# A change to a kernel

A Trainium2 kernel in Tile for eight cores. Each change is traced through the code before it is run; then its result is given, and at the end why.

## The inputs

From the reference program:

~~~python
D_MODEL = 1024
BATCH = 1
SEQ = 256
DEPTH = 1
GRID_W = 64
D_MIX = D_MODEL
HEAD_DIM = 64
N_Q_HEADS = 8
N_KV_HEADS = 2
GQA_GROUP = N_Q_HEADS // N_KV_HEADS
ATTN_W = N_Q_HEADS * HEAD_DIM
KV_W = N_KV_HEADS * HEAD_DIM
LRU_W = D_MIX - ATTN_W
LRU_BLOCKS = 8
LRU_BW = LRU_W // LRU_BLOCKS
LRU_C = 8.0
CONV_W = 4
CONV_PAD_L = 2
ROPE_THETA = 10000.0
ROPE_HALF = HEAD_DIM // 2
Q_BLOCK = 128
N_EXPERTS = 32
TOP_K = 4
D_FF = D_MODEL
SWIGLU_ALPHA = 1.702
SWIGLU_LIMIT = 7.0
MOE_BLOCK = 256
NORM_EPS = 1e-5
IN_W = ATTN_W + 2 * KV_W + 2 * LRU_W
kernel_name = 'hybrid_attn_rglru_moe_encoder'
_drawn_inputs = setup_float32
def setup_float32(seed: int = 0) -> dict:
    key = jax.random.key(0)
    ks = jax.random.split(key, 32)
    f32 = jnp.float32
    L = DEPTH
    def nrm(k, shape, fan_in):
        return jax.random.normal(k, shape, f32) * (fan_in ** -0.5)
    def gain(k, shape):
        return 1.0 + 0.05 * jax.random.normal(k, shape, f32)
    def bias(k, shape, s=0.01):
        return s * jax.random.normal(k, shape, f32)
    u = jax.random.uniform(ks[10], (L, 2, LRU_W), f32, minval=0.9, maxval=0.999)
    sgm = u ** (1.0 / LRU_C)
    lru_lam = jnp.log(sgm) - jnp.log1p(-sgm)
    return {
        'x': jax.random.normal(ks[0], (BATCH, SEQ, D_MODEL), f32),
        'norm1_g': gain(ks[1], (L, D_MODEL)),
        'w_in': nrm(ks[2], (L, D_MODEL, IN_W), D_MODEL),
        'q_norm_g': gain(ks[3], (L, HEAD_DIM)),
        'k_norm_g': gain(ks[4], (L, HEAD_DIM)),
        'conv_w': nrm(ks[5], (L, CONV_W, LRU_W), CONV_W),
        'conv_b': bias(ks[6], (L, LRU_W)),
        'lru_wa': nrm(ks[7], (L, 2, LRU_BLOCKS, LRU_BW, LRU_BW), LRU_BW),
        'lru_ba': bias(ks[8], (L, 2, LRU_W), 0.1),
        'lru_wi': nrm(ks[9], (L, 2, LRU_BLOCKS, LRU_BW, LRU_BW), LRU_BW),
        'lru_bi': bias(ks[11], (L, 2, LRU_W), 0.1),
        'lru_lam': lru_lam,
        'attn_out_g': gain(ks[12], (L, ATTN_W)),
        'lru_out_g': gain(ks[13], (L, LRU_W)),
        'w_out': nrm(ks[14], (L, D_MIX, D_MODEL), D_MIX),
        'norm2_g': gain(ks[15], (L, D_MODEL)),
        'w_router': nrm(ks[16], (L, D_MODEL, N_EXPERTS), D_MODEL),
        'b_router': bias(ks[17], (L, N_EXPERTS)),
        'w_gate': nrm(ks[18], (L, N_EXPERTS, D_MODEL, D_FF), D_MODEL),
        'b_gate': bias(ks[19], (L, N_EXPERTS, D_FF)),
        'w_up': nrm(ks[20], (L, N_EXPERTS, D_MODEL, D_FF), D_MODEL),
        'b_up': bias(ks[21], (L, N_EXPERTS, D_FF)),
        'w_down': nrm(ks[22], (L, N_EXPERTS, D_FF, D_MODEL), D_FF),
        'b_down': bias(ks[23], (L, N_EXPERTS, D_MODEL)),
        'final_g': gain(ks[24], (D_MODEL,)),
    }
def setup_float32(seed=0):
    import zlib
    import numpy as np
    out = dict(_drawn_inputs(seed))
    spreads = {}
    factors = {'b_gate': 8.0, 'b_up': 23.963, 'b_down': 8.0}
    for name, (base, spread) in spreads.items():
        noise = np.random.default_rng([zlib.crc32(name.encode()), seed]).standard_normal(out[name].shape)
        drawn = base * np.exp(spread * noise) if base else spread * noise
        out[name] = __import__('jax').numpy.asarray(drawn.astype(out[name].dtype))
    for name, factor in factors.items():
        out[name] = (out[name] * factor).astype(out[name].dtype)
    return out
def setup_inputs():
    return {k: jnp.asarray(v).astype(jnp.bfloat16) for k, v in setup_float32(0).items()}
~~~

## The kernel

This version passes the check below.

~~~python
import math
import numpy as np
import ml_dtypes
import concourse.bass as bass
from concourse import mybir
BF = mybir.dt.bfloat16
FH = mybir.dt.float16
F32 = mybir.dt.float32
ALU = mybir.AluOpType
ACT = mybir.ActivationFunctionType
AX = mybir.AxisListType
GROUPS = [list(range(8))]
CAP = 128
RING = 50
OUTST = 4
def input_shard_spec():
    c = ("core_a", "core_b", "hbm")
    return {
        "conv_w": (None, None, c),
        "conv_b": (None, c),
        "lru_wa": (None, None, c, None, None),
        "lru_wi": (None, None, c, None, None),
        "lru_ba": (None, None, c),
        "lru_bi": (None, None, c),
        "lru_lam": (None, None, c),
        "attn_out_g": (None, c),
        "lru_out_g": (None, c),
        "w_out": (None, None, c),
        "w_router": (None, c, None),
        "w_gate": (None, c, None, None),
        "b_gate": (None, c, None),
        "w_up": (None, c, None, None),
        "b_up": (None, c, None),
        "w_down": (None, c, None, None),
        "b_down": (None, c, None),
    }
def _consts():
    bf = ml_dtypes.bfloat16
    d = np.arange(64)
    t = np.arange(256)
    inv = 10000.0 ** (-(np.arange(16, dtype=np.float64)) / 16)
    pos = np.where(d[:, None] < 32, (t // 64)[None, :], (t % 64)[None, :])
    ang = pos * inv[d % 16][:, None]
    cs = np.concatenate([np.cos(ang), np.sin(ang)], 1).astype(np.float32)
    p = np.arange(128)
    rot = np.zeros((128, 128))
    for m in range(128):
        if m % 32 < 16:
            rot[m + 16, m] = -1.0
        else:
            rot[m - 16, m] = 1.0
    blk64 = (p[:, None] // 64 == p[None, :] // 64) * 1.0
    b4 = (p[:, None] % 64 // 2 == p[None, :] % 64 // 2) * 1.0
    utri = (p[:, None] < p[None, :]) * 1.0
    iota1 = np.tile(np.arange(1, 129)[None, :], (128, 1)) * 1.0
    sel2 = np.stack([p < 64, p >= 64], 1) * 1.0
    ind = np.zeros((128, 512))
    for j in range(4):
        ind[j, j * 128:(j + 1) * 128] = 1.0
    ind[4, :] = 1.0
    cb = np.concatenate([rot, blk64, sel2, utri, iota1, b4], 1).astype(bf)
    return np.eye(128).astype(bf), cs, cb, ind[0:5].astype(bf)
def kernel(tc, ins, outs):
    nc = tc.nc
    out = outs[0]
    id_np, cs_np, cb_np, in_np = _consts()
    id_d = nc.inline_tensor(id_np, name="const_ident")
    cs_d = nc.inline_tensor(cs_np, name="const_rope")
    in_d = nc.inline_tensor(in_np, name="const_ind")
    cb_d = nc.inline_tensor(cb_np, name="const_tab")
    pid = nc.partition_id()
    kvh = pid // 4
    V, S, G, T = nc.vector, nc.scalar, nc.gpsimd, nc.tensor
    EACT = mybir.EngineType.Activation
    def rsqrt(dst, src, scale, bias, post=0.0):
        S.activation(dst, src, ACT.Ln, scale=scale, bias=bias)
        S.activation(dst, dst, ACT.Exp, scale=-0.5, bias=post)
    with tc.sbuf_pool(name="const", bufs=1) as cp, tc.sbuf_pool(name="wring", bufs=RING) as wp, \
            tc.sbuf_pool(name="work", bufs=1) as sp:
        sync, act, pool = nc.sync, nc.scalar, nc.gpsimd
        eps = cp.tile([128, 4], F32, name="eps")
        V.memset(eps[:, 0:1], 1e-5)
        V.memset(eps[:, 1:2], 1e-30)
        V.memset(eps[0:64, 2:3], math.log(0.125))
        V.memset(eps[64:128, 2:3], 0.0)
        V.memset(eps[:, 3:4], 1e-6)
        ones = cp.tile([128, 128], BF, name="ones")
        V.memset(ones[:], 1.0)
        xn = sp.tile([128, 2, 1024], BF, name="xn")
        win = sp.tile([128, 8, 384], BF, name="win")
        wsrc = ins["w_in"][0].rearrange("(k p) n -> p k n", p=128)
        def load_win(o, base, idx):
            sync.dma_start(out=win[:, :, o:o + 64], in_=wsrc[:, :, bass.ds(idx * 64 + base, 64)])
        for c in range(2):
            sync.dma_start(out=xn[:, c, :], in_=ins["x"][0, c * 128:(c + 1) * 128, :])
        load_win(0, 0, pid)
        load_win(64, 512, kvh)
        load_win(128, 768, pid)
        load_win(256, 1280, pid)
        load_win(320, 640, kvh)
        g1r = sp.tile([8, 128], BF, name="g1r")
        act.dma_start(out=g1r[:], in_=ins["norm1_g"][0, :].rearrange("(k p) -> k p", p=128))
        ident = cp.tile([128, 128], BF, name="ident")
        act.dma_start(out=ident[:], in_=id_d[:, :])
        cb = cp.tile([128, cb_np.shape[1]], BF, name="cb")
        act.dma_start(out=cb[:], in_=cb_d[:, :])
        rot, blk64 = cb[:, 0:128], cb[:, 128:256]
        sel2 = cb[:, 256:258]
        utri, iota1, b4 = [cb[:, 258 + i * 128:386 + i * 128] for i in range(3)]
        ind5t = cp.tile([128, 512], BF, name="ind5")
        G.memset(ind5t[:], 0.0)
        ind5 = ind5t[:]
        Ra = sp.tile([8, 128], BF, name="Ra")
        Rb = sp.tile([3, 128], BF, name="Rb")
        g2r = sp.tile([8, 128], BF, name="g2r")
        pool.dma_start(out=Ra[0:4, 0:64], in_=ins["conv_w"][0])
        pool.dma_start(out=Ra[4:5, 0:64], in_=ins["conv_b"][0:1, :])
        for row, k in ((5, "lru_lam"), (6, "lru_ba"), (7, "lru_bi")):
            pool.dma_start(out=Ra[row:row + 1, :], in_=ins[k][0].flatten().unsqueeze(0))
        pool.dma_start(out=Rb[0:1, 0:64], in_=ins["q_norm_g"][0:1, :])
        pool.dma_start(out=Rb[0:1, 64:128], in_=ins["k_norm_g"][0:1, :])
        lw = sp.tile([64, 2, 2, 64], BF, name="lw")
        pool.dma_start(out=lw[:, 0, :, :], in_=ins["lru_wa"][0, :, 0].rearrange("d i j -> i d j"))
        pool.dma_start(out=lw[:, 1, :, :], in_=ins["lru_wi"][0, :, 0].rearrange("d i j -> i d j"))
        cs = sp.tile([128, 2, 256], F32, name="cs")
        pool.dma_start(out=cs[0:64, :, :], in_=cs_d[:, :].rearrange("p (a t) -> p a t", a=2))
        pool.dma_start(out=Rb[1:2, 0:64], in_=ins["lru_out_g"][0:1, :])
        pool.dma_start(out=Rb[1:2, 64:128], in_=ins["attn_out_g"][0:1, :])
        pool.dma_start(out=Rb[2:3, :], in_=ins["norm2_g"][0:1, bass.ds(pid * 128, 128)])
        wo = sp.tile([128, 8, 128], BF, name="wo")
        for h in range(2):
            sync.dma_start(out=wo[64 * (1 - h):64 * (1 - h) + 64, :, :],
                           in_=ins["w_out"][0, 512 * h:512 * h + 512, :].rearrange("(r p) n -> p r n", p=64))
        xs = sp.tile([128, 2, 128], BF, name="xs")
        sync.dma_start(out=xs[:], in_=ins["x"][0].rearrange("(p c) n -> p c n", c=2)[:, :, bass.ds(pid * 128, 128)])
        wrb = sp.tile([128, 32], BF, name="wrb")
        sync.dma_start(out=wrb[:], in_=ins["w_router"][0])
        brb = sp.tile([128, 32], BF, name="brb")
        sync.dma_start(out=brb[:], in_=ins["b_router"][0, :].partition_broadcast(128))
        sync.dma_start(out=g2r[:], in_=ins["norm2_g"][0, :].rearrange("(k p) -> k p", p=128))
        gfb = sp.tile([128, 256], BF, name="gfb")
        bgu = sp.tile([128, 4, 3, 2, 128], BF, name="bgu")
        V.memset(bgu[:], 0.0)
        V.memset(bgu[0:5, :, 1, :, :], 1.0)
        bdn = sp.tile([1, 1024], BF, name="bdn")
        wt = {}
        hist = []
        def load_small(dst, src):
            return lambda: sync.dma_start(out=dst, in_=src)
        fg = ins["final_g"]
        small = [load_small(ind5t[0:5, :], in_d[:, :]), load_small(bdn[:], ins["b_down"][0, 3:4, :])]
        for i, kk in enumerate(("b_gate", "b_up", "b_down")):
            for hf in range(2):
                small.append(load_small(bgu[0:4, :, i, hf, :], ins[kk][0].rearrange("e (h j f) -> h j e f", h=2, j=4)[hf]))
        for hf in range(2):
            small.append(load_small(gfb[hf * 64:hf * 64 + 64, :],
                                    bass.AP(fg.tensor if isinstance(fg, bass.AP) else fg, hf * 512,
                                            [[0, 32], [256, 2], [1, 256]])))
        def load_w(dst, src, outst=OUTST):
            d = sync.dma_start(out=dst, in_=src)
            if len(hist) >= outst:
                tc.add_manual_dep(d.ins, hist[-outst].ins.name,
                                  mybir.DependencyInfo(mybir.DependencyClass.Sync, mybir.DependencyReason.DATA))
            hist.append(d)
        order = [(0, "w_gate"), (0, "w_up")]
        for e in range(1, 4):
            order += [(e, "w_gate"), (e - 1, "w_down"), (e, "w_up")]
        order.append((3, "w_down"))
        for e, k in order:
            if True:
                for j in range(8):
                    w = wp.tile([128, 1024], BF, name="wt", tag="wt")
                    wt[e, k, j] = w
                    if e < 3 or k != "w_down":
                        load_w(w[:], ins[k][0, e, 128 * j:128 * j + 128, :])
                        if len(hist) > 4 and small:
                            small.pop(0)()
        for hf in range(2):
            for j in range(8):
                load_w(wt[3, "w_down", j][:, hf * 512:hf * 512 + 512],
                       ins["w_down"][0, 3, 128 * j:128 * j + 128, hf * 512:hf * 512 + 512], 7)
        ev1f = sp.tile([128, 8, 132], F32, name="ev1f")
        ev1 = ev1f[:].bitcast(FH)
        ev2f = sp.tile([128, 8, 194], F32, name="ev2f")
        ev2 = ev2f[:].bitcast(BF)
        ev3 = sp.tile([128, 8, 256], BF, name="ev3")
        ev4 = sp.tile([128, 8, 256], BF, name="ev4")
        def xchg(dst, src, kind, stream=None):
            with tc.collective(replica_groups=GROUPS, shared_outs=[dst], sems=1, stream=stream or dst.name) as cc:
                (r,) = cc.sems
                inc = cc.remote_dma_broadcast_einops(dst, src, remote_sem=r, **kind)
                cc.wait_inc(r, inc, acquire=[dst])
        hi, lo = slice(64, 128), slice(0, 64)
        ET = mybir.EngineType
        with tc.psum_pool(name="ps1", bufs=1) as pp, tc.sbuf_pool(name="p1", bufs=1) as q:
            man = tc.manual_schedule(engines={ET.PE, ET.Activation, ET.DVE, ET.Pool})
            man.__enter__()
            S.preload_act_table_set("natural_log_exp_and_others")
            up = q.tile([128, 260], FH, name="up")
            V.memset(up[:], 0.0)
            junk = q.tile([128, 1024], BF, name="junk")
            junk2 = q.tile([128, 1024], BF, name="junk2")
            ss1 = q.tile([128, 2], F32, name="ss1")
            r1n = q.tile([128, 2], F32, name="r1n")
            xs16 = q.tile([128, 2, 1024], FH, name="xs16")
            ident16 = cp.tile([128, 128], FH, name="ident16")
            identf = cp.tile([128, 128], F32, name="identf")
            S.activation(junk[:], xn[:, 0, :], ACT.Square, accum_out=ss1[:, 0:1])
            rsqrt(r1n[:, 0:1], ss1[:, 0:1], 1.0 / 1024, eps[:, 0:1])
            V.tensor_copy(ident16[:], ident[:])
            V.scalar_tensor_tensor(junk2[:], xn[:, 1, :], 1.0, xn[:, 1, :], ALU.mult, ALU.mult, accum_out=ss1[:, 1:2])
            rsqrt(r1n[:, 1:2], ss1[:, 1:2], 1.0 / 1024, eps[:, 0:1])
            V.tensor_scalar_mul(xs16[:, 0, :], xn[:, 0, :], r1n[:, 0:1])
            prm = pp.tile([128, 32], F32, name="prm", tag="b7")
            T.matmul(prm[:, 0:8], g1r[:], ident[0:8, 0:8], start=True, stop=True)
            g1 = q.tile([128, 8], F32, name="g1")
            V.tensor_copy(g1[:], prm[:, 0:8])
            V.tensor_scalar_mul(xs16[:, 1, :], xn[:, 1, :], r1n[:, 1:2])
            xT = q.tile([128, 8, 256], FH, name="xT")
            tps = [pp.tile([128, 4, 256], FH, name=f"tp{hb}", tag=f"b{hb}") for hb in range(2)]
            for c in range(2):
                for k in range(8):
                    T.transpose(tps[k % 2][:, k // 2, c * 128:(c + 1) * 128], xs16[:, c, k * 128:(k + 1) * 128], ident16[:])
            for k in range(8):
                if k % 2:
                    S.activation(xT[:, k, :], tps[1][:, k // 2, :], ACT.Copy, scale=g1[:, k:k + 1])
                else:
                    V.tensor_scalar_mul(xT[:, k, :], tps[0][:, k // 2, :], g1[:, k:k + 1])
            V.tensor_copy(Ra[0:5, 64:128], Ra[0:5, 0:64])
            G.tensor_copy(win[:, :, 192:256], win[:, :, 128:192])
            hX = pp.tile([128, 256], F32, name="hX", tag="b3")
            hA = pp.tile([128, 256], F32, name="hA", tag="b4")
            hG = pp.tile([64, 256], F32, name="hG", tag="b5")
            hV = pp.tile([128, 2, 64], F32, name="hV", tag="b6")
            T.matmul(prm[:, 8:16], Ra[:], ident[0:8, 0:8], start=True, stop=True)
            for k in range(8):
                T.matmul(hA[:], win[:, k, 0:128], xT[:, k, :], start=(k == 0), stop=(k == 7))
            T.matmul(prm[:, 16:17], Rb[0:1, :], ident[0:1, 0:1], start=True, stop=True)
            for k in range(8):
                T.matmul(hX[:], win[:, k, 128:256], xT[:, k, :], start=(k == 0), stop=(k == 7))
            pa = q.tile([128, 8], F32, name="pa")
            V.tensor_copy(pa[:], prm[:, 8:16])
            dgw = q.tile([128, 4, 128], BF, name="dgw")
            G.tensor_tensor(dgw[:], ident[:].unsqueeze(1).broadcast_to([128, 4, 128]),
                            pa[:, 0:4].unsqueeze(2).broadcast_to([128, 4, 128]), ALU.mult)
            sa = q.tile([128, 2], F32, name="sa")
            S.activation(sa[:, 0:1], pa[:, 5:6], ACT.Abs)
            S.activation(sa[:, 0:1], sa[:, 0:1], ACT.Exp, scale=-1.0)
            S.activation(sa[:, 0:1], sa[:, 0:1], ACT.Ln, bias=1.0)
            pq = q.tile([128, 1], F32, name="pq")
            V.tensor_copy(pq[:], prm[:, 16:17])
            qg = q.tile([128, 256], FH, name="qg")
            V.tensor_scalar_mul(qg[:], hA[:], pq[:])
            sqk = q.tile([128, 256], BF, name="sqk")
            S.activation(sqk[:], hA[:], ACT.Square)
            nrm = pp.tile([128, 256], F32, name="nrm", tag="b7")
            T.matmul(nrm[:], blk64, sqk[:], start=True, stop=True)
            rq = pp.tile([128, 256], F32, name="rq", tag="b2")
            T.matmul(rq[:], rot, qg[:], start=True, stop=True)
            fac = q.tile([128, 256], F32, name="fac")
            rsqrt(fac[:], nrm[:], 1.0 / 64, eps[:, 3:4], eps[:, 2:3])
            G.tensor_copy(cs[hi, 0, :], cs[lo, 0, :])
            t1 = q.tile([128, 256], F32, name="t1")
            G.tensor_mul(t1[:], qg[:], cs[:, 0, :])
            G.tensor_copy(cs[hi, 1, :], cs[lo, 1, :])
            spl = q.tile([128, 4], F32, name="spl")
            bah = q.tile([128, 2], F32, name="bah")
            G.tensor_scalar_mul(bah[:], pa[:, 6:8], 0.5)
            G.tensor_scalar(sa[:, 1:2], pa[:, 5:6], -1.0, 0.0, ALU.mult, ALU.max)
            G.tensor_add(spl[:, 0:1], sa[:, 0:1], sa[:, 1:2])
            G.tensor_scalar_mul(spl[:, 1:2], spl[:, 0:1], -4.0)
            G.tensor_scalar_mul(spl[:, 2:3], spl[:, 0:1], 4.0)
            S.preload_act_table_set("exp_and_others")
            V.tensor_copy(up[:, 2:258], hX[:])
            xcp = pp.tile([128, 256], F32, name="xcp", tag="b0")
            for j in range(4):
                T.matmul(xcp[:], dgw[:, j, :], up[:, j:j + 256], start=(j == 0), stop=(j == 3))
            for k in range(8):
                T.matmul(hG[:], win[:, k, 256:320], xT[:, k, :], start=(k == 0), stop=(k == 7))
            xcb = q.tile([64, 256], FH, name="xcb")
            V.tensor_scalar_add(xcb[:], xcp[lo, :], pa[lo, 4:5])
            rp = pp.tile([128, 256], F32, name="rp", tag="b1")
            ip = pp.tile([128, 256], F32, name="ip", tag="b3")
            T.matmul(rp[:], lw[:, 0, :, :].rearrange("p a b -> p (a b)"), xcb[:], start=True, stop=True)
            T.matmul(ip[:], lw[:, 1, :, :].rearrange("p a b -> p (a b)"), xcb[:], start=True, stop=True)
            t2 = q.tile([128, 256], F32, name="t2")
            V.tensor_mul(t2[:], rq[:], cs[:, 1, :])
            V.tensor_add(t2[:], t2[:], t1[:])
            qr = q.tile([64, 256], FH, name="qr")
            kr = q.tile([64, 256], FH, name="kr")
            V.tensor_mul(qr[:], t2[lo, :], fac[lo, :])
            V.tensor_mul(kr[:], t2[hi, :], fac[hi, :])
            gt = q.tile([64, 256], F32, name="gt")
            V.tensor_copy(gt[:], hG[:])
            gx = q.tile([64, 256], F32, name="gx")
            G.tensor_mul(gx[:], gt[:], gt[:])
            G.tensor_scalar(gx[:], gx[:], 0.044715, 1.0, ALU.mult, ALU.add)
            G.tensor_mul(gx[:], gx[:], gt[:])
            thr_ = q.tile([128, 256], F32, name="thr_")
            S.activation(thr_[:], rp[:], ACT.Tanh, scale=0.5, bias=bah[:, 0:1])
            tz = q.tile([128, 256], F32, name="tz")
            S.activation(tz[:], thr_[:], ACT.Tanh, scale=spl[:, 2:3], bias=spl[:, 2:3])
            thi = q.tile([128, 256], F32, name="thi")
            S.activation(thi[:], ip[:], ACT.Tanh, scale=0.5, bias=bah[:, 1:2])
            sm = q.tile([128, 2], F32, name="sm")
            pes, scs = [], []
            nm = q.tile([128, 2], F32, name="nm")
            for c in range(2):
                sc = pp.tile([128, 256], F32, name=f"sc{c}", tag=("b4", "b7")[c])
                scs.append(sc)
                T.matmul(sc[:], qr[:, c * 128:(c + 1) * 128], kr[:], start=True, stop=True)
                V.tensor_reduce(nm[:, c:c + 1], sc[:], AX.X, ALU.max, negate=True)
            for c in range(2):
                for k in range(8):
                    T.matmul(hV[:, c, :], xT[:, k, c * 128:(c + 1) * 128], win[:, k, 320:384],
                             start=(k == 0), stop=(k == 7))
            xc = q.tile([128, 256], F32, name="xc")
            V.tensor_scalar_add(xc[:], xcp[:], pa[:, 4:5])
            den = q.tile([128, 256], F32, name="den")
            V.scalar_tensor_tensor(den[:], tz[:], 1.0, tz[:], ALU.add, ALU.mult)
            av = q.tile([128, 256], F32, name="av")
            S.activation(gx[:], gx[:], ACT.Tanh, scale=0.7978845608028654)
            S.preload_act_table_set("natural_log_exp_and_others")
            S.activation(den[:], den[:], ACT.Ln, bias=eps[:, 1:2])
            S.activation(den[:], den[:], ACT.Exp, scale=-0.5)
            S.activation(av[:], thr_[:], ACT.Exp, scale=spl[:, 1:2], bias=spl[:, 1:2])
            for c in range(2):
                pe = q.tile([128, 256], FH, name=f"pe{c}")
                pes.append(pe)
                S.activation(pe[:], scs[c][:], ACT.Exp, bias=nm[:, c:c + 1], accum_out=sm[:, c:c + 1])
            xi = q.tile([128, 256], F32, name="xi")
            V.scalar_tensor_tensor(xi[:], thi[:], 1.0, xc[:], ALU.add, ALU.mult)
            V.scalar_tensor_tensor(xi[:], xi[:], 0.7071067811865476, tz[:], ALU.mult, ALU.mult)
            vs = q.tile([128, 2, 64], FH, name="vs")
            V.tensor_copy(vs[:], hV[:])
            V.scalar_tensor_tensor(gx[:], gx[:], 1.0, gt[:], ALU.add, ALU.mult)
            V.tensor_mul(xi[:], xi[:], den[:])
            hs = q.tile([128, 256], F32, name="hs")
            V.tensor_tensor_scan(hs[lo, :], av[lo, :], xi[lo, :], 0.0, ALU.mult, ALU.add)
            V.reciprocal(sm[:], sm[:])
            pT = pp.tile([128, 2, 256], FH, name="pT", tag="b5")
            pTs = q.tile([128, 2, 256], FH, name="pTs")
            for c in range(2):
                V.tensor_scalar_mul(pes[c][:], pes[c][:], sm[:, c:c + 1])
                for s2 in range(2):
                    T.transpose(pT[:, s2, c * 128:(c + 1) * 128], pes[c][:, s2 * 128:(s2 + 1) * 128], ident16[:])
            V.tensor_tensor_scan(hs[hi, ::-1], av[hi, ::-1], xi[hi, ::-1], 0.0, ALU.mult, ALU.add)
            S.copy(pTs[:], pT[:])
            at = pp.tile([64, 256], F32, name="at", tag="b0")
            for s2 in range(2):
                T.matmul(at[:], vs[:, s2, :], pTs[:, s2, :], start=(s2 == 0), stop=(s2 == 1))
            prb = pp.tile([128, 2], F32, name="prb", tag="b1")
            T.matmul(prb[:], Rb[0:3, :], ident[0:3, 1:3], start=True, stop=True)
            pb = q.tile([128, 2], F32, name="pb")
            S.copy(pb[:], prb[:])
            pay1f = q.tile([128, 132], F32, name="pay1f")
            pay1 = pay1f[:].bitcast(FH)
            sq = q.tile([128, 256], BF, name="sq")
            hsum = q.tile([64, 256], F32, name="hsum")
            V.tensor_add(hsum[:], hs[hi, :], hs[lo, :])
            lru = q.tile([64, 256], F32, name="lru")
            V.scalar_tensor_tensor(lru[:], hsum[:], 0.5, gx[:], ALU.mult, ALU.mult)
            V.tensor_scalar_mul(pay1[lo, 0:256], lru[:], pb[lo, 0:1])
            S.activation(sq[hi, :], at[:], ACT.Square)
            S.activation(sq[lo, :], lru[:], ACT.Square)
            V.tensor_scalar_mul(pay1[hi, 0:256], at[:], pb[hi, 0:1])
            ssp = pp.tile([128, 4], F32, name="ssp", tag="b2")
            for c in range(2):
                T.matmul(ssp[:, 2 * c:2 * c + 2], sq[:, c::2], sel2, start=True, stop=True)
            V.tensor_copy(pay1f[:, 128:132], ssp[:])
            xchg(ev1f[:], pay1f[:], dict(repeat="R p f -> S p R f"))
            wr16 = q.tile([128, 32], FH, name="wr16")
            V.tensor_scalar_mul(wr16[:], wrb[:], pb[:, 1:2])
            xsp = pp.tile([128, 2, 128], BF, name="xsp", tag="b6")
            for c in range(2):
                T.transpose(xsp[:, c, :], xs[:, c, :], ident[:])
            xsT = q.tile([128, 2, 128], BF, name="xsT")
            V.tensor_copy(xsT[:], xsp[:])
            wop = pp.tile([128, 8, 128], BF, name="wop", tag="b1")
            for r in range(8):
                T.transpose(wop[:, r, :], wo[:, r, :], ident[:])
            woT = q.tile([128, 8, 128], BF, name="woT")
            S.copy(woT[:, 0:4, :], wop[:, 0:4, :])
            V.tensor_copy(woT[:, 4:8, :], wop[:, 4:8, :])
            xlp = pp.tile([128, 2, 32], F32, name="xlp", tag="b5")
            for c in range(2):
                T.matmul(xlp[:, c, :], xsT[:, c, :], wr16[:], start=True, stop=True)
            wrp = pp.tile([128, 8, 32], F32, name="wrp", tag="b0")
            for r in range(8):
                T.matmul(wrp[:, r, :], woT[:, r, :], wr16[:], start=True, stop=True)
            xlg = q.tile([128, 2, 32], F32, name="xlg")
            V.tensor_copy(xlg[:], xlp[:])
            wor = q.tile([128, 8, 32], FH, name="wor")
            V.tensor_copy(wor[:], wrp[:])
            g2p = pp.tile([128, 8], F32, name="g2p", tag="b2")
            T.matmul(g2p[:], g2r[:], ident[0:8, 0:8], start=True, stop=True)
            g2 = sp.tile([128, 8], F32, name="g2")
            S.copy(g2[:], g2p[:])
            V.tensor_copy(identf[:], ident[:])
            ssr = q.tile([128, 4], F32, name="ssr")
            V.tensor_reduce(ssr[:], ev1f[:, :, 128:132].rearrange("p r f -> p f r"), AX.X, ALU.add)
            ral = q.tile([128, 4], F32, name="ral")
            rsqrt(ral[:], ssr[:], 1.0 / 512, eps[:, 0:1])
            psL = pp.tile([128, 2, 128], F32, name="psL", tag="b3")
            psA = pp.tile([128, 2, 128], F32, name="psA", tag="b4")
            lgL = pp.tile([128, 2, 32], F32, name="lgL", tag="b6")
            lgA = pp.tile([128, 2, 32], F32, name="lgA", tag="b7")
            for c in range(2):
                for r in range(8):
                    T.matmul(psL[:, c, :], ev1[lo, r, c:256:2], wo[lo, r, :], start=(r == 0), stop=(r == 7))
                    T.matmul(psA[:, c, :], ev1[hi, r, c:256:2], wo[hi, r, :], start=(r == 0), stop=(r == 7))
            for c in range(2):
                for r in range(8):
                    T.matmul(lgL[:, c, :], ev1[lo, r, c:256:2], wor[lo, r, :], start=(r == 0), stop=(r == 7))
                    T.matmul(lgA[:, c, :], ev1[hi, r, c:256:2], wor[hi, r, :], start=(r == 0), stop=(r == 7))
            x2 = q.tile([128, 2, 128], F32, name="x2")
            pay2f = q.tile([128, 194], F32, name="pay2f")
            pay2 = pay2f[:].bitcast(BF)
            for c in range(2):
                V.scalar_tensor_tensor(x2[:, c, :], psL[:, c, :], ral[:, 2 * c:2 * c + 1], xs[:, c, :], ALU.mult, ALU.add)
                V.scalar_tensor_tensor(pay2[:, c * 128:(c + 1) * 128], psA[:, c, :], ral[:, 2 * c + 1:2 * c + 2],
                                       x2[:, c, :], ALU.mult, ALU.add)
                S.activation(junk[:, 0:128], pay2[:, c * 128:(c + 1) * 128], ACT.Square, accum_out=pay2f[:, 192 + c:193 + c])
            for c in range(2):
                V.scalar_tensor_tensor(xlg[:, c, :], lgL[:, c, :], ral[:, 2 * c:2 * c + 1], xlg[:, c, :], ALU.mult, ALU.add)
                V.scalar_tensor_tensor(pay2f[:, 128 + 32 * c:160 + 32 * c], lgA[:, c, :], ral[:, 2 * c + 1:2 * c + 2],
                                       xlg[:, c, :], ALU.mult, ALU.add)
            xchg(ev2f[:], pay2f[:], dict(repeat="R p f -> S p R f"))
            man.__exit__(None, None, None)
        with tc.psum_pool(name="ps2", bufs=1) as pp, tc.sbuf_pool(name="moe", bufs=2) as q, \
                tc.sbuf_pool(name="rt", bufs=1) as rt:
            B = {}
            for tag in ("gu00", "gu01", "gu10", "gu11", "m1", "m0", "y0", "y1"):
                B[tag] = pp.tile([128, 512], F32, name=tag, tag=tag)
                V.memset(B[tag][:], 0.0)
            def b4d(tag):
                return B[tag][:].rearrange("p (a b) -> p a b", a=4)
            def bbf(tag):
                return B[tag][:].bitcast(BF)
            lgs = rt.tile([128, 66], F32, name="lgs")
            V.tensor_reduce(lgs[:], ev2f[:, :, 128:194].rearrange("p r f -> p f r"), AX.X, ALU.add)
            r2 = rt.tile([128, 2], F32, name="r2")
            rsqrt(r2[:], lgs[:, 64:66], 1.0 / 1024, eps[:, 0:1])
            lg = rt.tile([128, 2, 32], F32, name="lg")
            m8 = rt.tile([128, 2, 8], F32, name="m8")
            nmx = rt.tile([128, 2], F32, name="nmx")
            ex = rt.tile([128, 2, 32], F32, name="ex")
            em = rt.tile([128, 2, 32], F32, name="em")
            sme = rt.tile([128, 2], F32, name="sme")
            gts = rt.tile([128, 2, 4], F32, name="gts")
            mk = rt.tile([128, 2, 4], BF, name="mk")
            for c in range(2):
                V.scalar_tensor_tensor(lg[:, c, :], lgs[:, 32 * c:32 * c + 32], r2[:, c:c + 1], brb[:], ALU.mult, ALU.add)
                V.max(m8[:, c, :], lg[:, c, :])
                V.tensor_scalar(mk[:, c, :], lg[:, c, bass.ds(pid * 4, 4)], m8[:, c, 3:4], None, ALU.is_ge)
            pos = B["m0"][:, 0:8].rearrange("p (c e) -> p c e", c=2)
            T.matmul(pos[:, 0, :], utri, mk[:, 0, :], start=True, stop=True)
            T.matmul(pos[:, 1, :], utri, mk[:, 1, :], start=True, stop=False)
            T.matmul(pos[:, 1, :], ones[:], mk[:, 0, :], start=False, stop=True)
            cntp = B["m1"][0:1, 0:4]
            for c in range(2):
                T.matmul(cntp, ones[:, 0:1], mk[:, c, :], start=(c == 0), stop=(c == 1))
            cnt = rt.tile([1, 4], mybir.dt.int32, name="cnt")
            V.tensor_scalar(cnt[:], cntp, 1.0, float(CAP), ALU.max, ALU.min)
            pm = rt.tile([128, 2, 4], F32, name="pm")
            V.scalar_tensor_tensor(pm[:], pos, 1.0, mk[:], ALU.add, ALU.mult)
            Pm = rt.tile([128, 4, 2, CAP], BF, name="Pm")
            for e in range(4):
                for c in range(2):
                    V.tensor_scalar(Pm[:, e, c, :], iota1, pm[:, c, e:e + 1], r2[:, c:c + 1], ALU.is_equal, ALU.mult)
            V.tensor_scalar_mul(nmx[:], m8[:, :, 0], -1.0)
            for c in range(2):
                S.activation(ex[:, c, :], lg[:, c, :], ACT.Exp, bias=nmx[:, c:c + 1])
                V.scalar_tensor_tensor(em[:, c, :], lg[:, c, :], m8[:, c, 3:4], ex[:, c, :], ALU.is_ge, ALU.mult,
                                       accum_out=sme[:, c:c + 1])
            V.reciprocal(sme[:], sme[:])
            for c in range(2):
                V.tensor_scalar_mul(gts[:, c, :], em[:, c, bass.ds(pid * 4, 4)], sme[:, c:c + 1])
            Pg = rt.tile([128, 4, 2, CAP], BF, name="Pg")
            for e in range(4):
                for c in range(2):
                    G.tensor_scalar(Pg[:, e, c, :], iota1, pm[:, c, e:e + 1], gts[:, c, e:e + 1], ALU.is_equal, ALU.mult)
            PgT = rt.tile([128, 4, 2, 128], BF, name="PgT")
            send = [rt.tile([128, 2, 512], BF, name=f"send{h}") for h in range(2)]
            ident8 = rt.tile([128, 128], BF, name="ident8")
            G.tensor_scalar_mul(ident8[:], ident[:], 0.125)
            man2 = tc.manual_schedule(engines={ET.PE, ET.Activation})
            man2.__enter__()
            reg1, reg2 = {}, {}
            def load_count(e):
                n = T.value_load(cnt[0:1, e:e + 1], min_val=1, max_val=CAP)
                reg1[e], reg2[e] = T.shape_register(2 * e), T.shape_register(2 * e + 1)
                T.move_shape([reg1[e], reg2[e]], [[(1, n)], [(1, n), (CAP, 4)]])
            yTs, xgs, gus, ggs, sgs, hs_, yss = {}, {}, {}, {}, {}, {}, {}
            def gather(e):
                xg = xgs[e] = rt.tile([128, 8, CAP], BF, name=f"xg{e}")
                for hb in range(2):
                    pg_ = b4d(f"m{hb}")
                    for kk in range(4):
                        k = hb * 4 + kk
                        for c in range(2):
                            if e == 0:
                                T.matmul(pg_[:, kk, :], ev2[:, k, c * 128:(c + 1) * 128], Pm[:, e, c, :],
                                         start=(c == 0), stop=(c == 1))
                            else:
                                T.matmul(pg_[:, kk, :].shape_from_register(reg1[e]), ev2[:, k, c * 128:(c + 1) * 128],
                                         Pm[:, e, c, :].shape_from_register(reg1[e]),
                                         start=(c == 0), stop=(c == 1))
                    V.tensor_tensor(xg[:, 4 * hb:4 * hb + 4, :], pg_,
                                    g2[:, 4 * hb:4 * hb + 4].unsqueeze(2).broadcast_to([128, 4, CAP]), ALU.mult)
            def proj(e, i):
                kn = ("w_gate", "w_up")[i]
                ps = [b4d(f"gu{i}{hf}") for hf in range(2)]
                for hf in range(2):
                    T.matmul(ps[hf].shape_from_register(reg2[e]), bgu[:, e, i, hf, :],
                             ind5.rearrange("p (a b) -> p a b", a=4).shape_from_register(reg2[e]),
                             start=True, stop=False, skip_group_check=True)
                for k in range(8):
                    for hf in range(2):
                        for fc in range(4):
                            f = hf * 4 + fc
                            T.matmul(ps[hf][:, fc, :].shape_from_register(reg1[e]), wt[e, kn, k][:, f * 128:(f + 1) * 128],
                                     xgs[e][:, k, :].shape_from_register(reg1[e]),
                                     start=False, stop=(k == 7), skip_group_check=True)
                gus[e, i] = ps
                for hf in range(2):
                    if i == 0:
                        gg = ggs[e, hf] = q.tile([128, 4, CAP], BF, name=f"gg{hf}")
                        V.tensor_scalar_min(gg[:], ps[hf], 7.0)
                        sg = sgs[e, hf] = q.tile([128, 4, CAP], BF, name=f"sg{hf}")
                        S.activation(sg[:], gg[:], ACT.Sigmoid, scale=1.702)
                        V.tensor_mul(sg[:], sg[:], gg[:])
                    else:
                        if hf == 0:
                            hs_[e] = q.tile([128, 8, CAP], BF, name="h")
                        uu = ggs[e, hf]
                        V.tensor_scalar(uu[:], ps[hf], 8.0, -6.0, ALU.min, ALU.max)
                        V.tensor_mul(hs_[e][:, hf * 4:hf * 4 + 4, :], uu[:], sgs[e, hf][:])
            def down_a(e):
                yT = yTs[e] = q.tile([128, 8, CAP], BF, name="yT")
                ps = [b4d(f"y{hf}") for hf in range(2)]
                for hf in range(2):
                    T.matmul(ps[hf].shape_from_register(reg2[e]), bgu[:, e, 2, hf, :],
                             ind5.rearrange("p (a b) -> p a b", a=4).shape_from_register(reg2[e]),
                             start=True, stop=False, skip_group_check=True)
                for k in range(8):
                    for hf in range(2):
                        for dc in range(4):
                            d = (hf * 4 + dc) * 128
                            T.matmul(ps[hf][:, dc, :].shape_from_register(reg1[e]), wt[e, "w_down", k][:, d:d + 128],
                                     hs_[e][:, k, :].shape_from_register(reg1[e]), start=False, stop=(k == 7),
                                     skip_group_check=True)
                S.copy(yT[:, 0:4, :], ps[0])
                V.tensor_copy(yT[:, 4:8, :], ps[1])
            def down_b(e):
                ys = yss[e] = rt.tile([128, 1024], BF, name=f"ys{e}")
                yt = bbf("y0")
                for dc in range(8):
                    T.transpose(yt[:, dc * 128:dc * 128 + 128], yTs[e][:, dc, :], ident[:])
                S.copy(ys[:, 0:512], yt[:, 0:512])
                V.tensor_copy(ys[:, 512:1024], yt[:, 512:1024])
            def gates_t():
                for e in range(4):
                    pt_ = bbf(f"m{e % 2}")[:, 0:256].rearrange("p (c t) -> p c t", c=2)
                    for c in range(2):
                        T.transpose(pt_[:, c, :], Pg[:, e, c, :], ident[:])
                    S.copy(PgT[:, e, :, :], pt_)
            ys = rt.tile([128, 1024], BF, name="ys3")
            ss3 = rt.tile([128, 1], F32, name="ss3")
            jk = rt.tile([128, 256], BF, name="jk")
            cms, y = {}, {}
            def comb(hf, part):
                b = hf * 512
                for c in range(2):
                    if part == 0:
                        tag = f"m{c}" if hf == 0 else f"gu0{c}"
                        cm = cms[hf, c] = B[tag]
                        T.matmul(cm[:], ident8[:], ev2[:, 4 * hf:4 * hf + 4, c * 128:(c + 1) * 128], start=True, stop=False)
                    for e in ((0, 1), (2,))[part]:
                        T.matmul(cms[hf, c][:], PgT[:, e, c, :], yss[e][:, b:b + 512], start=False, stop=False)
            def last(hf):
                for c in range(2):
                    T.matmul(cms[hf, c][:], PgT[:, 3, c, :], ys[:, hf * 512:hf * 512 + 512], start=False, stop=True)
                S.copy(send[hf][:, 0, :], cms[hf, 0][:])
                V.tensor_copy(send[hf][:, 1, :], cms[hf, 1][:])
            def a2a(hf):
                hh = slice(hf * 64, hf * 64 + 64)
                xchg(ev3[hh], send[hf][:].rearrange("p c (q f) -> p (c q) f", q=2),
                     dict(rearrange="R (S a) b c -> S (a b) R c", sizes=dict(a=16)), stream=f"a2a{hf}")
            def reduce(hf):
                hh = slice(hf * 64, hf * 64 + 64)
                for r in range(8):
                    T.matmul(x3p[hh, :], ident[hh, hh], ev3[hh, r, :], start=(r == 0), stop=(r == 7))
                S.activation(jk[hh, :], x3p[hh, :], ACT.Square, accum_out=ss3[hh, :])
            ybank = {0: ("y1", "gu10"), 1: ("y0", "gu11")}
            def down3_bias(hf):
                for i in range(2):
                    b = hf * 512 + i * 256
                    y[hf, i] = B[ybank[hf][i]][:, 0:256]
                    T.matmul(y[hf, i], ones[0:1, :], bdn[:, b:b + 256], start=True, stop=False)
            def down3(hf, k0, k1):
                for k in range(k0, k1):
                    for i in range(2):
                        b = hf * 512 + i * 256
                        T.matmul(y[hf, i], hs_[3][:, k, :], wt[3, "w_down", k][:, b:b + 256],
                                 start=False, stop=(k == 7))
                if k1 == 8:
                    b = hf * 512
                    S.copy(ys[:, b:b + 256], y[hf, 0])
                    V.tensor_copy(ys[:, b + 256:b + 512], y[hf, 1])
            gather(0)
            load_count(0)
            proj(0, 0)
            load_count(1)
            gather(1)
            proj(0, 1)
            load_count(2)
            gather(2)
            proj(1, 0)
            down_a(0)
            gates_t()
            proj(1, 1)
            down_b(0)
            load_count(3)
            gather(3)
            proj(2, 0)
            down_a(1)
            proj(2, 1)
            down_b(1)
            comb(0, 0)
            proj(3, 0)
            comb(1, 0)
            down_a(2)
            proj(3, 1)
            down_b(2)
            down3_bias(0)
            comb(0, 1)
            comb(1, 1)
            down3(0, 0, 8)
            down3_bias(1)
            down3(1, 0, 4)
            last(0)
            a2a(0)
            down3(1, 4, 8)
            last(1)
            S.preload_act_table_set("natural_log_exp_and_others")
            a2a(1)
            x3p = B["m0"][:, 0:256]
            reduce(0)
            reduce(1)
            b4f = rt.tile([128, 128], F32, name="b4f")
            G.tensor_copy(b4f[:], b4)
            s3p = B["m1"][:, 0:1]
            T.matmul(s3p, b4f[:], ss3[:], start=True, stop=True)
            r3 = rt.tile([128, 1], F32, name="r3")
            rsqrt(r3[:], s3p, 1.0 / 1024, eps[:, 0:1])
            man2.__exit__(None, None, None)
            pay4 = rt.tile([128, 256], BF, name="pay4")
            V.scalar_tensor_tensor(pay4[:], x3p, r3[:], gfb[:], ALU.mult, ALU.mult)
            xchg(ev4[:], pay4[:], dict(repeat="R p f -> S p R f"))
            ov = out[0].rearrange("(r t) (h q f) -> h q t r f", r=8, h=2, q=2)
            for hf in range(2):
                for qq in range(2):
                    (sync, act)[qq].dma_start(out=ov[hf, qq], in_=ev4[hf * 64 + qq:hf * 64 + 64:2, :, :])
~~~

## The check

Each version is built for the chip and then run in the instruction-level simulator with its race detector on. The run must end, and the outputs must be finite and agree with the reference within bounds. A version can fail by a data race, a semaphore race, a deadlock, NaN or inf, wrong values, a read of memory that it has not written, or a refusal by the build. The simulator fills memory that was never written with NaN and refuses most reads of bytes that still belong to an earlier tile. Tile gives a tile its slot at its first write; tiles of one tag take their slots in the order in which the code first writes them, while other ready work may be reordered; a deadlock over slots is found when the kernel is built.

## Change 1, to the kernel above

~~~diff
--- before.py
+++ after.py
@@ -50,7 +50,8 @@
         else:
             rot[m - 16, m] = 1.0
     blk64 = (p[:, None] // 64 == p[None, :] // 64) * 1.0
-    b4 = (p[:, None] % 64 // 2 == p[None, :] % 64 // 2) * 1.0
+    b4 = (p[:, None] // 4 == p[None, :] // 4) * 1.0
+    perm = (p[:, None] % 64 // 2 * 4 + p[:, None] // 64 * 2 + p[:, None] % 2 == p[None, :]) * 1.0
     utri = (p[:, None] < p[None, :]) * 1.0
     iota1 = np.tile(np.arange(1, 129)[None, :], (128, 1)) * 1.0
     sel2 = np.stack([p < 64, p >= 64], 1) * 1.0
@@ -58,7 +59,7 @@
     for j in range(4):
         ind[j, j * 128:(j + 1) * 128] = 1.0
     ind[4, :] = 1.0
-    cb = np.concatenate([rot, blk64, sel2, utri, iota1, b4], 1).astype(bf)
+    cb = np.concatenate([rot, blk64, sel2, utri, iota1, b4, perm], 1).astype(bf)
     return np.eye(128).astype(bf), cs, cb, ind[0:5].astype(bf)
 def kernel(tc, ins, outs):
     nc = tc.nc
@@ -106,7 +107,7 @@
         act.dma_start(out=cb[:], in_=cb_d[:, :])
         rot, blk64 = cb[:, 0:128], cb[:, 128:256]
         sel2 = cb[:, 256:258]
-        utri, iota1, b4 = [cb[:, 258 + i * 128:386 + i * 128] for i in range(3)]
+        utri, iota1, b4, perm = [cb[:, 258 + i * 128:386 + i * 128] for i in range(4)]
         ind5t = cp.tile([128, 512], BF, name="ind5")
         G.memset(ind5t[:], 0.0)
         ind5 = ind5t[:]
@@ -152,10 +153,8 @@
         for i, kk in enumerate(("b_gate", "b_up", "b_down")):
             for hf in range(2):
                 small.append(load_small(bgu[0:4, :, i, hf, :], ins[kk][0].rearrange("e (h j f) -> h j e f", h=2, j=4)[hf]))
-        for hf in range(2):
-            small.append(load_small(gfb[hf * 64:hf * 64 + 64, :],
-                                    bass.AP(fg.tensor if isinstance(fg, bass.AP) else fg, hf * 512,
-                                            [[0, 32], [256, 2], [1, 256]])))
+        small.append(load_small(gfb[:], bass.AP(fg.tensor if isinstance(fg, bass.AP) else fg, 0,
+                                                [[0, 32], [256, 4], [1, 256]])))
         def load_w(dst, src, outst=OUTST):
             d = sync.dma_start(out=dst, in_=src)
             if len(hist) >= outst:
@@ -508,7 +507,9 @@
                                          start=(c == 0), stop=(c == 1))
                     V.tensor_tensor(xg[:, 4 * hb:4 * hb + 4, :], pg_,
                                     g2[:, 4 * hb:4 * hb + 4].unsqueeze(2).broadcast_to([128, 4, CAP]), ALU.mult)
-            def proj(e, i):
+            def keep_warm(tag):
+                T.matmul(B[tag][:], ident8[:], ind5, start=True, stop=True)
+            def proj(e, i, warm=None):
                 kn = ("w_gate", "w_up")[i]
                 ps = [b4d(f"gu{i}{hf}") for hf in range(2)]
                 for hf in range(2):
@@ -522,6 +523,8 @@
                             T.matmul(ps[hf][:, fc, :].shape_from_register(reg1[e]), wt[e, kn, k][:, f * 128:(f + 1) * 128],
                                      xgs[e][:, k, :].shape_from_register(reg1[e]),
                                      start=False, stop=(k == 7), skip_group_check=True)
+                    if warm:
+                        keep_warm(warm)
                 gus[e, i] = ps
                 for hf in range(2):
                     if i == 0:
@@ -536,7 +539,7 @@
                         uu = ggs[e, hf]
                         V.tensor_scalar(uu[:], ps[hf], 8.0, -6.0, ALU.min, ALU.max)
                         V.tensor_mul(hs_[e][:, hf * 4:hf * 4 + 4, :], uu[:], sgs[e, hf][:])
-            def down_a(e):
+            def down_a(e, warm=None):
                 yT = yTs[e] = q.tile([128, 8, CAP], BF, name="yT")
                 ps = [b4d(f"y{hf}") for hf in range(2)]
                 for hf in range(2):
@@ -550,6 +553,8 @@
                             T.matmul(ps[hf][:, dc, :].shape_from_register(reg1[e]), wt[e, "w_down", k][:, d:d + 128],
                                      hs_[e][:, k, :].shape_from_register(reg1[e]), start=False, stop=(k == 7),
                                      skip_group_check=True)
+                    if warm:
+                        keep_warm(warm)
                 S.copy(yT[:, 0:4, :], ps[0])
                 V.tensor_copy(yT[:, 4:8, :], ps[1])
             def down_b(e):
@@ -590,8 +595,7 @@
             def reduce(hf):
                 hh = slice(hf * 64, hf * 64 + 64)
                 for r in range(8):
-                    T.matmul(x3p[hh, :], ident[hh, hh], ev3[hh, r, :], start=(r == 0), stop=(r == 7))
-                S.activation(jk[hh, :], x3p[hh, :], ACT.Square, accum_out=ss3[hh, :])
+                    T.matmul(x3p, perm[hh, :], ev3[hh, r, :], start=(hf == 0 and r == 0), stop=(hf == 1 and r == 7))
             ybank = {0: ("y1", "gu10"), 1: ("y0", "gu11")}
             def down3_bias(hf):
                 for i in range(2):
@@ -630,8 +634,8 @@
             comb(0, 0)
             proj(3, 0)
             comb(1, 0)
-            down_a(2)
-            proj(3, 1)
+            down_a(2, "gu10")
+            proj(3, 1, "y1")
             down_b(2)
             down3_bias(0)
             comb(0, 1)
@@ -648,6 +652,7 @@
             x3p = B["m0"][:, 0:256]
             reduce(0)
             reduce(1)
+            S.activation(jk[:], x3p, ACT.Square, accum_out=ss3[:])
             b4f = rt.tile([128, 128], F32, name="b4f")
             G.tensor_copy(b4f[:], b4)
             s3p = B["m1"][:, 0:1]
@@ -658,7 +663,7 @@
             pay4 = rt.tile([128, 256], BF, name="pay4")
             V.scalar_tensor_tensor(pay4[:], x3p, r3[:], gfb[:], ALU.mult, ALU.mult)
             xchg(ev4[:], pay4[:], dict(repeat="R p f -> S p R f"))
-            ov = out[0].rearrange("(r t) (h q f) -> h q t r f", r=8, h=2, q=2)
+            ov = out[0].flatten().rearrange("(r p f) -> p r f", r=8, p=128)
             for hf in range(2):
-                for qq in range(2):
-                    (sync, act)[qq].dma_start(out=ov[hf, qq], in_=ev4[hf * 64 + qq:hf * 64 + 64:2, :, :])
+                hh = slice(hf * 64, hf * 64 + 64)
+                (sync, act)[hf].dma_start(out=ov[hh], in_=ev4[hh, :, :])
~~~

### Trace

1. The hunks in order.
   - `_consts`: `b4` becomes groups of four adjacent partitions; `perm` [128,128] is added and `cb` grows by 128 bf16 columns.
   - The unpack of `cb` takes four slices.
   - `gfb` is loaded by one DMA of 128 partitions instead of two of 64.
   - `keep_warm(tag)` is a 512-column matmul into `B[tag]`; `proj` and `down_a` call it once per k when `warm` is set.
   - `reduce` multiplies by `perm[hh, :]` into all 128 partitions of `x3p`, one group over both halves; the Square moves after both.
   - `down_a(2, "gu10")` and `proj(3, 1, "y1")` are the warm calls.
   - The output view changes, and its four DMAs become two.

2. Constant table. Columns: rot 128, blk64 128, sel2 2, utri 128, iota1 128, b4 128, perm 128, in all 770. The slices start at 258, 386, 514, 642; the last ends at 770. The tile takes `cb_np.shape[1]`, so the shape follows. The growth is 256 bytes per partition. The values 0 and 1 are exact in bf16. Closed.

3. Permutation. `perm[p, m] = 1` where m = (p%64//2)*4 + (p//64)*2 + p%2. For p=0: m=0; p=1: 1; p=2: 4; p=63: 31*4+1=125; p=64: 2; p=65: 3; p=127: 124+2+1=127. It is a bijection. Precedence: `p % 64 // 2 * 4` runs left to right, and `==` comes last. Before, partition p of `x3p` held half p//64, quarter p%2, token p%64//2. After, m = 4t + 2h + q, so each token has four adjacent rows, and `b4` with p//4 groups those four. Consistent.

4. `reduce`. `T.matmul(x3p, perm[hh, :], ev3[hh, r, :], ...)`: lhsT is [64,128], rhs [64,256], output [128,256]. Contraction partitions are 0..63 for hf=0 and 64..127 for hf=1, and both operands start at the same partition. The sum over p of perm[p,m]*ev3[p,r,:] gives, for hf=0, rows with h=0 and exact zeros elsewhere; hf=1 fills the rest. Does zero times ev3 risk NaN? ev3[hh] is fully received by the a2a, so it is finite. The flag start is set at hf=0, r=0 only and stop at hf=1, r=7: 16 matmuls in one group. The first clears the bits over all four quadrants of the bank and sets columns 0..255; the later 15 accumulate. Nothing else writes m0 between: `comb` and `last(0)` used m0 earlier, and `S.copy(send[0][:, 0, :], cms[0, 0][:])` reads it, a tracked dependency.

5. Row tiles. Do matmuls from row tile 0 and row tile 64 into one bank collide? The PSUM page of the Trainium skill says two TensorE writes from different row tiles of one tiling mode into one bank and quadrant at the same time raise a collision, and that software must order them. Here the hf=0 matmuls use rows 0..63 and the hf=1 matmuls rows 64..127, both writing m0 on all quadrants. In the previous code, `reduce(0)` used rows 0..63 into partitions 0..63 and `reduce(1)` rows 64..127 into 64..127, so quadrants differed. In phase 1, psL and psA deliberately have separate banks for lo and hi. So the new code puts two row tiles into one bank × quadrant, the last matmul of hf=0 directly before the first of hf=1 in PE order. Does a wait separate them? hf=1 waits for the a2a(1) receive, which was sent after `last(1)`. `reduce(0)` needs only ev3[0:64], whose exchange began earlier. Where stream 0 arrives well before stream 1, PE idles between them and no overlap arises. If ev3[64:] were already in place when reduce(0) starts, the eighth and ninth matmul would be adjacent. a2a(0) is triggered after `last(0)`, with half of down3 (8 matmuls of 256 columns) and `last(1)` between it and a2a(1), so a gap between arrivals is likely, though no printed line fixes it. The code gives only queue order, which the tile notes call insufficient across row tiles. This is a possible fault, carried to the end.

6. `keep_warm`. `T.matmul(B[tag][:], ident8[:], ind5, ...)`: lhsT [128,128] bf16, rhs [128,512] bf16, output [128,512] F32, one bank. ind5t is memset to zero on all 128 partitions and rows 0..4 come by DMA, so all is written. ident8 is written by G before. Legal shape.

7. Is gu10 free during `down_a(2, "gu10")`? Order: proj(2,1) wrote gu10 and gu11 and V reads both; then down_b(1), comb(0,0), proj(3,0), comb(1,0) (gu00, gu01 banks), down_a(2), proj(3,1). proj(2,1)'s readers of gu10 (`V.tensor_scalar(uu[:], ps[hf], ...)`) come before, tracked by Tile. proj(3,1) opens gu10 next with `start=True`. Nothing live there. hs_[2], which down_a(2) reads, depends on those V reads already.

8. Is y1 free during `proj(3, 1, "y1")`? down_a(2) writes y0 and y1; `V.tensor_copy(yT[:, 4:8, :], ps[1])` reads y1 before the first keep_warm by program order, a dependency. down_b(2) reads yT and writes y0 through `bbf("y0")`. down3_bias(0) starts y1 with `start=True` over columns 0..255 after. Closed. Does the warm matmul disturb an open group in another bank? first_mm clears only its own 2 KiB bank, so gu10/gu11 in proj(3,1) and y0/y1 in down_a(2) are untouched: tags differ. Stale columns: partial shapes n < CAP leave the rest of gu10 with warm values, 0.125 × ind rows 0..4. They are finite, and the warm result is overwritten by start on the bias matmul for the n columns. Columns past n reach hs_[3] as finite values; do they count in full-width down3? Their ys rows meet PgT rows for slots beyond the count, all zero. Finite times zero is zero.

9. `gfb`. The AP [[0,32],[256,4],[1,256]] gives partition 4t+2h+q feature offset 256*(2h+q). Matches step 3's row order. The destination is 128 × 256, source 32*4*256 elements, equal in count. The shape relation [32,4,256] against [128,256] is of the same kind as [32,2,256] against [64,256]. `small` has 2+6+1=9 entries, popped by far more than nine loads; all go.

10. Square. `jk[:]` and `ss3[:]` full 128; x3p read after both halves, written rows 128. s3p sums with b4f per token. pay4 [128,256] is complete.

11. Output. Flat index = r*32768 + p*256 + f; token r*32 + p//4, column (p%4)*256+f: matches. ov is p r f, `ov[hh]` [64,8,256], and `ev4[hh, :, :]` has the same shape. The two DMAs write disjoint DRAM regions.

12. Weighing. Values, shapes and coverage close everywhere. The riskiest new access is the shared m0 bank written from row tiles 0 and 64. It turns into an overlap only if the first hf=1 matmul runs beside the last hf=0 one. Both are 64-row matmuls of one accumulation group, with the second half held until the later-sent a2a(1) lands by its `cc.wait_inc(r, inc, acquire=[dst])`; that wait bounds when hf=1 starts, but no line holds it until hf=0 has drained. The printed lines make a conflict possible, not certain, and the likely gap between arrivals speaks for a run without one. The forecast leans to a pass, with a PSUM conflict as the likeliest failure.

Verdict before the run: it passes the check (chance of passing: 66 in 100).

### Result

The version failed with a data race.

~~~text
concourse.bass_interp.WorkerRaceCondition: Worker process crashed during simulation: 1 (exit code 1), 2 (exit code 1), 3 (exit code 1), 4 (exit code 1), 6 (exit code 1), 7 (exit code 1), 8 (exit code 1)
Worker 1 raised bass_rust.PsumBankConflict: PSUM bank conflict (core 0): PE WRITE(m0_771) and the earlier PE WRITE(m0_771) both use PSUM bank 5, partitions 0-31, and nothing orders them: the earlier instruction is PE instruction #2140 and engine PE is only synchronized with PE instructions through #2124. PSUM collision: two Tensor Engine matmuls from different row tiles (stationary operands at SBUF partitions 0 and 64, tiling mode 64x128) write the same PSUM bank quadrant (partitions 0-127 and 0-127) without ordering. The PE array runs different row tiles of one tiling mode concurrently; on tr [cut]
Prior Instruction I-1919 :  PE Matmult out=[dt.float32@m0_771_set:[[512, 128], [1, 256]]] in=[dt.bfloat16@ev3_379_set+1792:[[2048, 64], [1, 256]], dt.bfloat16@cb_131_set+642:[[770, 64], [1, 128]]] start_tensor_calc=False stop_tensor_calc=False tile_size=(64, 128) tile_position=(0, 0) ldweights=False  layer=timed_kernel
Current Instruction I-1920 :  PE Matmult wait:S[DMAHOSTGEN0_88]>=48 out=[dt.float32@m0_771_set:[[512, 128], [1, 256]]] in=[dt.bfloat16@ev3_379_set+131072:[[2048, 64], [1, 256]], dt.bfloat16@cb_131_set+49922:[[770, 64], [1, 128]]] start_tensor_calc=False stop_tensor_calc=False tile_size=(64, 128) tile_position=(64, 0) ldweights=False  layer=timed_kernel
Prior Instruction Traceback:
File "kernel.py", line 653, in kernel
reduce(0)
File "kernel.py", line 598, in reduce
T.matmul(x3p, perm[hh, :], ev3[hh, r, :], start=(hf == 0 and r == 0), stop=(hf == 1 and r == 7))
~~~

## Trying a fix

Step 5 found this fault. I-1919 is its eighth matmul (`ev3` offset 1792 = 7*256), I-1920 its ninth (131072 = 64*2048); bank 5 holds `m0_771`. The wait `DMAHOSTGEN0_88>=48` orders no PE write. One 128-row contraction leaves a single row tile.

~~~diff
--- before.py
+++ after.py
@@ -593,8 +593,7 @@
                 xchg(ev3[hh], send[hf][:].rearrange("p c (q f) -> p (c q) f", q=2),
                      dict(rearrange="R (S a) b c -> S (a b) R c", sizes=dict(a=16)), stream=f"a2a{hf}")
-            def reduce(hf):
-                hh = slice(hf * 64, hf * 64 + 64)
+            def reduce():
                 for r in range(8):
-                    T.matmul(x3p, perm[hh, :], ev3[hh, r, :], start=(hf == 0 and r == 0), stop=(hf == 1 and r == 7))
+                    T.matmul(x3p, perm, ev3[:, r, :], start=(r == 0), stop=(r == 7))
             ybank = {0: ("y1", "gu10"), 1: ("y0", "gu11")}
             def down3_bias(hf):
@@ -651,6 +650,5 @@
             a2a(1)
             x3p = B["m0"][:, 0:256]
-            reduce(0)
-            reduce(1)
+            reduce()
             S.activation(jk[:], x3p, ACT.Square, accum_out=ss3[:])
             b4f = rt.tile([128, 128], F32, name="b4f")
~~~

Eight matmuls replace sixteen, all with stationary operands at partition 0, so no second row tile writes `m0`. The bijection `perm` puts the same sums on all 128 rows. Each matmul now reads both acquired halves of `ev3` and so waits for both exchanges; their sends precede it and need nothing from it. The Square, `pay4` and the output had not run before the stop and could hide a second fault, but their indices recount correctly. Chance of passing: 93 in 100.

The patched version passed the check.

The run confirms that one 128-row contraction removes the conflict on `m0` and that the Square, `pay4` and the new output agree with the reference; the patched version was not run on a chip. That the wait "orders no PE write" holds only for the first half's matmuls: the message gives PE as synchronized through #2124, and the eighth matmul, #2140, comes after that. The patch cures the fault and keeps `perm`. It gives up starting the first half's matmuls before the second exchange arrives. Separate banks for the halves, added afterwards, would be another place to mend.

## Why change 1 failed

The deciding rule stands in the Trainium skill's PSUM page and in the message: TensorE writes from different row tiles of one tiling mode into one bank and quadrant need ordering by software. Before the change, `x3p[hh, :]` kept the two halves in different quadrants.

A run on a chip could go wrong when the two halves overlap: that page reports error 1004 from 4 columns per matmul upward, and these have 256.

The trace in hindsight. Step 5 found the pair and step 12 let it go. Step 12 set "the likely gap between arrivals" against "no line holds it until hf=0 has drained", and so treated timing as protection. The detector asks for an order, and `cc.wait_inc(r, inc, acquire=[dst])` makes later accesses of the acquired half of `ev3` wait for a count of arrivals. It gives no order to the first half's PE writes of `m0`, which come after this core's send and which that count does not depend on. If the first exchange lands late, the ninth matmul can follow the eighth directly.

Step 5 also held the answer in its comparison with the former line, whose halves used different quadrants, and with the separate banks of `psL` and `psA`.

The recounted numbers agree: 770 columns of `cb`, 9 entries in `small`, the row order 4t + 2h + q. The patched version passed, so the check found no second fault behind the first.

To carry over. When a change widens or moves the output of matmuls whose operands start at different SBUF partitions (0 and 64 here), check whether two row tiles now write one PSUM bank and quadrant. If they do, a likely gap in time does not order them, and a wait on the later tile's input data does so only where that data depends on the earlier matmuls having completed.
